# A change to a kernel

A Trainium2 kernel in raw Bass. Each change is traced through the code before it is run; then its result is given, and at the end why.

## The inputs

From the reference program:

~~~python
D_MODEL = 1024
BATCH = 1
SEQ = 512
DEPTH = 2
DEC_BATCH = 1
DEC_SEQ = 32
PAST_LEN = 256
CHUNK = 64
Q_BLOCK = 128
N_HEADS = 8
HEAD_DIM = 64
V_DIM = 2 * HEAD_DIM
ATTN_QK = N_HEADS * HEAD_DIM
ATTN_V = N_HEADS * V_DIM
D_LRU = D_MODEL
LRU_BLOCKS = 16
LRU_BW = D_LRU // LRU_BLOCKS
CONV_W = 4
LRU_C = 8.0
D_FF = 4 * D_MODEL
EPS = 1e-6
NEG = -1e30
IN_SIZES = (ATTN_QK, ATTN_QK, ATTN_QK, ATTN_QK, ATTN_V, D_LRU, D_LRU, D_MODEL, D_MODEL)
D_IN = 4 * ATTN_QK + ATTN_V + 2 * D_LRU + 2 * D_MODEL
kernel_name = "hybrid_diffattn_rglru_streaming_step"
_drawn_inputs = setup_inputs
def setup_inputs(seed: int = 0) -> dict:
    key = jax.random.key(seed)
    ks = jax.random.split(key, 32)
    f32 = jnp.float32
    nrm = lambda k, s, sc: jax.random.normal(k, s, f32) * sc
    gain = lambda k, s: 1.0 + 0.05 * jax.random.normal(k, s, f32)
    u = jax.random.uniform(ks[20], (DEPTH, D_LRU), f32, 0.9, 0.999)
    a_base = u ** (1.0 / LRU_C)
    lru_lambda = jnp.log(a_base) - jnp.log1p(-a_base)
    return {
        'x_prompt': nrm(ks[0], (BATCH, SEQ, D_MODEL), 1.0),
        'x_sample': nrm(ks[1], (DEC_BATCH, DEC_SEQ, D_MODEL), 1.0),
        'cache_k': nrm(ks[2], (DEPTH, DEC_BATCH, PAST_LEN, 2 * N_HEADS, HEAD_DIM), 1.0),
        'cache_v': nrm(ks[3], (DEPTH, DEC_BATCH, PAST_LEN, N_HEADS, V_DIM), 1.0),
        'state_conv': nrm(ks[4], (DEPTH, DEC_BATCH, CONV_W - 1, D_LRU), 1.0),
        'state_lru': nrm(ks[5], (DEPTH, DEC_BATCH, D_LRU), 0.5),
        'w_in': nrm(ks[6], (DEPTH, D_MODEL, D_IN), D_MODEL ** -0.5),
        'lambda_q1': nrm(ks[7], (DEPTH, HEAD_DIM), 0.1),
        'lambda_k1': nrm(ks[8], (DEPTH, HEAD_DIM), 0.1),
        'lambda_q2': nrm(ks[9], (DEPTH, HEAD_DIM), 0.1),
        'lambda_k2': nrm(ks[10], (DEPTH, HEAD_DIM), 0.1),
        'g_sub': gain(ks[11], (DEPTH, V_DIM)),
        'conv_w': nrm(ks[12], (DEPTH, CONV_W, D_LRU), CONV_W ** -0.5),
        'conv_b': nrm(ks[13], (DEPTH, D_LRU), 0.01),
        'w_rg': nrm(ks[14], (DEPTH, LRU_BLOCKS, LRU_BW, LRU_BW), LRU_BW ** -0.5),
        'b_rg': nrm(ks[15], (DEPTH, D_LRU), 0.01),
        'w_ig': nrm(ks[16], (DEPTH, LRU_BLOCKS, LRU_BW, LRU_BW), LRU_BW ** -0.5),
        'b_ig': nrm(ks[17], (DEPTH, D_LRU), 0.01),
        'lru_lambda': lru_lambda,
        'w_branch_attn': nrm(ks[18], (DEPTH, ATTN_V, D_MODEL), ATTN_V ** -0.5),
        'w_branch_lru': nrm(ks[19], (DEPTH, D_LRU, D_MODEL), D_LRU ** -0.5),
        'w_out': nrm(ks[21], (DEPTH, D_MODEL, D_MODEL), D_MODEL ** -0.5),
        'w_up': nrm(ks[22], (DEPTH, D_MODEL, D_FF), D_MODEL ** -0.5),
        'w_down': nrm(ks[23], (DEPTH, D_FF, D_MODEL), D_FF ** -0.5),
        'g_mix_pre': gain(ks[24], (DEPTH, D_MODEL)),
        'g_mix_post': gain(ks[25], (DEPTH, D_MODEL)),
        'g_mlp_pre': gain(ks[26], (DEPTH, D_MODEL)),
        'g_mlp_post': gain(ks[27], (DEPTH, D_MODEL)),
    }
def setup_inputs(seed=0):
    import zlib
    import numpy as np
    out = dict(_drawn_inputs(seed))
    spreads = {}
    factors = {'lambda_q2': 3.328, 'b_rg': 29.665, 'b_ig': 8.0}
    for name, (base, spread) in spreads.items():
        noise = np.random.default_rng([zlib.crc32(name.encode()), seed]).standard_normal(out[name].shape)
        drawn = base * np.exp(spread * noise) if base else spread * noise
        out[name] = __import__('jax').numpy.asarray(drawn.astype(out[name].dtype))
    for name, factor in factors.items():
        out[name] = (out[name] * factor).astype(out[name].dtype)
    return out
~~~

## The kernel

This version passes the check below. Parts that the changes do not touch are left out, as marked.

~~~python
import math
from contextlib import ExitStack
import concourse.bass as bass
from concourse import mybir
P = 128
ALU = mybir.AluOpType
ACT = mybir.ActivationFunctionType
F32 = mybir.dt.float32
F32R = mybir.dt.float32r
EPS = 1e-6
NHEAD = 8
HD = 64
# ... lines 13 to 23 left out
LW = 548
LH = LW // 2
# ... lines 26 to 29 left out
(R_GPRE, R_GPOST, R_MPRE, R_MPOST, R_CW, R_CB, R_BR, R_BI, R_LAM, R_SC, R_SL) = (0, 1, 2, 3, 4, 8, 9, 10, 11, 12, 15)
NEG_DIST = 2.6e32
HW = (288, 256)
HC = (slice(0, 288), slice(288, 544))
# ... lines 34 to 40 left out
def need(eng, sem, value, first=False):
    if first or isinstance(value, int) and value <= 0:
        return
    eng.wait_ge(sem, value)
# ... lines 45 to 55 left out
def hybrid_encoder(nc, A, out):
    DEPTH = A["w_in"].shape[0]
    with ExitStack() as ctx:
# ... lines 59 to 72 left out
            return o
        def sb(name, shape, dt=F32):
            size = 4
            for s in shape[1:]:
                size *= s
            return at(name, shape, dt, room(size))
        def sem(name):
            return ctx.enter_context(nc.semaphore(name))
        TILE = NT * 4
        X = sb("X", [P, KT, NT])
        W_RAW_AT = room(WR * KT * P * 4)
        w_raw = at("w_raw", [P, WR, KT, P], F32, W_RAW_AT)
        w_lo = at("w_lo", [P, WR, KT, P], F32R, W_RAW_AT)
        W_HI_AT = room(2 * KT * P * 4)
        S_AT = room(14592)
        w_hi = at("w_hi", [P, 5, KT, P], F32R, W_HI_AT)
        ident = sb("ident", [P, P])
        ones = sb("ones", [P, P])
        bias_p = sb("bias_p", [P, 2, NP_])
        bias_s = sb("bias_s", [NS, 2, NKS])
        par = sb("par", [P, KT, 32])
        first_gain = sb("first_gain", [P, KT])
        gs = sb("gs", [P, 2])
        neg_lam = sb("neg_lam", [P, 2])
        eps_col = sb("eps_col", [P, 1])
        warm = sb("warm", [P, 1])
        rs_tok = sb("rs_tok", [P, 5])
        mx = sb("mx", [P, 2, 4])
        neg_mx = sb("neg_mx", [P, 2, 4])
        lsum = sb("lsum", [P, 2, 4])
        rl = sb("rl", [P, 2, 4])
# ... lines 104 to 110 stand in the diff
        h_lo = at("h_lo", [P, KT, NT], F32R, H_AT + KT * TILE)
        l_hi = at("l_hi", [P, KT, NT], F32R, H_AT)
        m_hi = at("m_hi", [P, KT, NT], F32R, H_AT + KT * TILE)
        BIG = room(4 * KT * TILE)
        O = at("O", [P, KT, NT], F32, BIG)
        o_lo = at("o_lo", [P, KT, NT], F32R, BIG)
        L = at("L", [P, KT, NT], F32, BIG + KT * TILE)
        l_lo = at("l_lo", [P, KT, NT], F32R, BIG + KT * TILE)
        GA = at("GA", [P, KT, NT], F32, BIG + 2 * KT * TILE)
        m_lo = at("m_lo", [P, KT, NT], F32R, BIG + 2 * KT * TILE)
        qk_hi = at("qk_hi", [P, 4, NT], F32R, BIG + 3 * KT * TILE)
        qk_lo = at("qk_lo", [P, 4, NT], F32R, BIG + 3 * KT * TILE + 4 * TILE)
        GB = at("GB", [P, KT, NT], F32, BIG + 3 * KT * TILE)
        u_hi = at("u_hi", [P, 16, NT], F32R, BIG)
        u_lo = at("u_lo", [P, 16, NT], F32R, BIG + 16 * TILE)
        V_AT = room(5 * 256 * 4 * 2 + 8192)
        v_hi = at("v_hi", [P, 5, 2, VD], F32R, V_AT)
        v_lo = at("v_lo", [P, 5, 2, VD], F32R, V_AT + 5120)
        pk_hi = at("pk_hi", [P, 2, PAST], F32R, V_AT + 10240)
        pk_lo = at("pk_lo", [P, 2, PAST], F32R, V_AT + 12288)
        pv_hi = at("pv_hi", [P, 2, 2 * VD], F32R, V_AT + 14336)
        pv_lo = at("pv_lo", [P, 2, 2 * VD], F32R, V_AT + 16384)
        o_hi = at("o_hi", [P, KT, NT], F32R, V_AT)
        Y = at("Y", [P, KT, NT], F32, V_AT)
        s1 = at("s1", [P, 1792], F32, S_AT)
        s2 = at("s2", [P, 1024], F32, S_AT + 7168)
        pt_lo = at("pt_lo", [P, 1024], F32R, S_AT + 10496)
        stage = at("stage", [P, 2, 5, P], F32, S_AT + 4096)
        sq_o = at("sq_o", [P, NT], F32, S_AT + 9216)
        rr_end = at("rr_end", [P, NT], F32, S_AT + 9216 + TILE)
        R_AT = room(7 * 552 * 4)
        U = at("U", [P, 2, 552], F32, R_AT)
        o_ = R_AT + 2 * 552 * 4
        uc, tr, aa, ti, tm = (at(n, [P, LW], F32, o_ + i * 552 * 4) for i, n in enumerate(["uc", "tr", "aa", "ti", "tm"]))
# ... lines 145 to 159 left out
        gain_row = at("gain_row", [KT, P], F32, BIG + 7 * 4096 + 1024)
        y_out = at("y_out", [P, 5, 2, 512], F32, BIG)
        last_t = at("last_t", [P, P], F32, BIG + 5 * 4096)
        PJ = ctx.enter_context(nc.psum_tensor("PJ", [P, 2, 2, 512], F32))
        PX = ctx.enter_context(nc.psum_tensor("PX", [P, 4, 512], F32))
        w_landed = [sem(f"w_landed{i}") for i in range(WR + 1)]
        w_hi_ready, w_lo_ready, tile_done, evacuated = map(sem, ("w_hi_ready", "w_lo_ready", "tile_done", "evacuated"))
        x_landed = [sem(f"x_landed{g}") for g in range(5)]
        par_landed, lam_landed, gain_landed, gain_turned, gain_ready = map(sem, ("par_landed", "lam_landed", "gain_landed", "gain_turned", "gain_ready"))
        small_landed, x_in_act, x_in_dve = map(sem, ("small_landed", "x_in_act", "x_in_dve"))
        const_step, ident_ready = sem("const_step"), sem("ident_ready")
        lambda_chain, param_chain = sem("lambda_chain"), sem("param_chain")
        x_turned, par_turned, par_step, lam_step, lam_act = map(
            sem, ("x_turned", "par_turned", "par_step", "lam_step", "lam_act"))
        h_hi_ready, h_lo_ready, x_squared, x_summed, x_ssq, x_rs = map(
            sem, ("h_hi_ready", "h_lo_ready", "x_squared", "x_summed", "x_ssq", "x_rs"))
        y_squared, y_summed, y_ssq, y_rs, y_scaled, x_new = map(
            sem, ("y_squared", "y_summed", "y_ssq", "y_rs", "y_scaled", "x_new"))
        half_done, half_evacuated, first_halves_out, xsq_ready = map(
            sem, ("half_done", "half_evacuated", "first_halves_out", "xsq_ready"))
        rs_turned, rs_tok_ready = sem("rs_turned"), sem("rs_tok_ready")
        qk_hi_ready, qk_lo_ready, k_turned, k_staged = map(sem, ("qk_hi_ready", "qk_lo_ready", "k_turned", "k_staged"))
        v_bank_done, v_hi_ready, v_lo_ready = sem("v_bank_done"), sem("v_hi_ready"), sem("v_lo_ready")
        stored = [sem("stored0"), sem("stored1")]
        v_stored = sem("v_stored")
        past_landed, past_turned, pk_hi_ready, pk_lo_ready, pv_hi_ready, pv_lo_ready = map(
            sem, ("past_landed", "past_turned", "pk_hi_ready", "pk_lo_ready", "pv_hi_ready", "pv_lo_ready"))
        bias_ready, scores_done, biased, max_ready, exp_done, norm_step, p_ready = map(
            sem, ("bias_ready", "scores_done", "biased", "max_ready", "exp_done", "norm_step", "p_ready"))
        p_turned, pt_hi_ready, pt_lo_ready, pv_done, o_placed = map(
# ... lines 190 to 197 stand in the diff
        f_gained, half_trio = sem("f_gained"), sem("half_trio")
        out_turned, last_turned, last_placed, out_stored = map(sem, ("out_turned", "last_turned", "last_placed", "out_stored"))
        out_placed, out_placed_dve = sem("out_placed"), sem("out_placed_dve")
        last_stored = sem("last_stored")
        def own_wait(eng):
            eng.nop(nofuse=True)
        def out_bank(grp, half):
            if grp in (1, 2):
                return PX[:, 2, :] if (grp, half) == (1, 0) else PJ[:, 1, 0, :] if (grp, half) == (1, 1) else PX[:, 3 * half, :]
            if grp == 3:
                return PX[:, 1, :] if half == 0 else PJ[:, 1, 1, :]
            return PJ[:, 0, half, :]
        def raw(n):
            return first_raw[:] if n.slot == WR else w_raw[:, n.slot, :, :]
        def low(n):
            return first_lo if n.slot == WR else w_lo[:, n.slot, :, :]
        def mixer_tile(l, first, r, j):
            return TileNo(TL * l + first + 4 * r + j, j, deep=True, apart=2 * l + 1)
        def pair_tile(l, p, i):
            n = TL * l + 12 * p + i
            if p == 0 and i == 0:
                return TileNo(n, WR, WR, 0, apart=2 * l)
            if p == 0 and i < 5:
                return TileNo(n, i % WR, i % WR, 0, apart=2 * l + 1)
            hi = 2 if i == 5 else (i + p + (i > 5)) % 2
            return TileNo(n, i % WR, hi, n - (2 if i in (5, 6, 7) else 1), apart=2 * l + 1)
        def gate_b_tile(l, i):
            if i < 2:
                return TileNo(TL * l + T_GB + i, i, apart=2 * l + 1)
            return TileNo(TL * l + T_GB + i, i % WR, deep=True, apart=2 * l + 1)
# ... lines 228 to 246 left out
        def cols(g):
            return slice(0, P) if g == 0 else slice(NS + P * (g - 1), NS + P * g)
# ... lines 249 to 261 left out
        def turned_block(t, i, kt):
            qs = Q_ORDER[UNITS[t][0]]
            w, n = (NS, 3) if qs == 0 else (P, qs)
            return slice(w * (n * i + kt), w * (n * i + kt) + w)
# ... lines 266 to 296 left out
        def pre_gain(S, k):
            return first_gain[:, k:k + 1] if S == 0 else gain(S // 2, k, R_MPRE if S % 2 else R_GPRE)
        def x_bank(g, b):
            return PX[:, b, :] if g == 4 else PX[:, 2 + b, :] if g == 3 else PJ[:, g - 1, b, :]
        def gain(l, k, row):
            return par[:, k, 16 * l + row:16 * l + row + 1]
        SMALL = [(row, name) for row, name in (
            (R_GPRE, "g_mix_pre"), (R_GPOST, "g_mix_post"), (R_MPRE, "g_mlp_pre"), (R_MPOST, "g_mlp_post"),
            (R_CB, "conv_b"), (R_BR, "b_rg"), (R_BI, "b_ig"), (R_LAM, "lru_lambda"), (R_SL, "state_lru"))]
# ... lines 306 to 317 left out
        def _(sp):
# ... lines 319 to 326 left out
            def load_early(n, source):
                need(sp, tile_done, n.value - 2 * WR + 1)
# ... lines 329 to 331 left out
            def load_layer(l):
# ... lines 333 to 342 left out
                sp.wait_ge(lru_step, 12 * 8 * (l + 1))
# ... lines 344 to 358 left out
            for i in range(WR + 1):
                load_apart(pair_tile(0, 0, i), pair_source(0, 0, i))
                if i == 1:
                    load_x(3)
                    load_x(4)
            for l in range(DEPTH):
                load_layer(l)
                if l < DEPTH - 1:
                    sp.wait_ge(x_ssq, 3 * l + 3)
                    load_apart(pair_tile(l + 1, 0, 0), pair_source(l + 1, 0, 0))
                    load_early(pair_tile(l + 1, 0, WR), pair_source(l + 1, 0, WR))
                    for i in range(1, WR):
                        load(pair_tile(l + 1, 0, i), pair_source(l + 1, 0, i))
            for g in range(5):
                sp.wait_ge(out_placed, 2 * g + 2 if g < 3 else g + 4)
                need(sp, out_placed_dve, g - 2)
                to = out["y_sample"][0] if g == 0 else out["y_prompt"][0, P * (g - 1):P * g, :]
                sp.dma_start(to, y_out[0:NS if g == 0 else P, g, :, :].rearrange("p a b -> p (a b)")).then_inc(out_stored, 16)
            sp.wait_ge(out_stored, 16 * 5)
        @block.gpsimd
        def _(pool):
            pool.memset(ident[:], 0.0).then_inc(const_step, 1)
            pool.wait_ge(const_step, 1)
            pool.affine_select(out=ident[:], in_=ident[:], compare_op=ALU.not_equal, fill=1.0, base=0,
                               pattern=[[-1, P]], channel_multiplier=1).then_inc(ident_ready, 1)
            pool.iota(bias_p[:, 1, :], [[-1, NP_]], base=NP_ - P, channel_multiplier=1,
                      allow_small_or_imprecise_dtypes=True).then_inc(const_step, 1)
            pool.iota(bias_s[:, 1, :], [[-1, NKS]], base=PAST, channel_multiplier=1,
                      allow_small_or_imprecise_dtypes=True).then_inc(const_step, 1)
            for row, name in SMALL[4:]:
                load_small(pool, row, name, small_landed)
# ... lines 390 to 396 stand in the diff
                with nc.allow_non_contiguous_dma(reason="128 values"):
# ... lines 398 to 410 stand in the diff
                need(pool, past_turned, g, first=p == 0)
                need(pool, pv_lo_ready, g, first=p == 0)
                if p > 0:
                    need(pool, lru_step, 24 * (g - 1), first=p == 1)
                elif l > 0:
                    pool.wait_ge(x_new, x_whole(2 * l))
                else:
                    pool.wait_ge(x_in_dve, 5)
                own_wait(pool)
                for m in range(2):
                    pool.dma_start(pk_raw[:, :, m, :], A["cache_k"][l, 0].rearrange("(a t) (m h) d -> m t a (h d)", t=P, m=2)[m][
                        :, :, P * p:P * p + P]).then_inc(past_landed, 16)
                pool.dma_start(pv_raw[:], A["cache_v"][l, 0].rearrange("(a t) h d -> t a (h d)", t=P)[
                    :, :, 256 * p:256 * p + 256]).then_inc(past_landed, 16)
            def past_lo(g):
                pool.wait_ge(pv_hi_ready, g + 1)
                pool.tensor_tensor(pv_lo[:], pv_raw[:], pv_hi[:].bitcast(F32), ALU.subtract).then_inc(pv_lo_ready, 1)
            def store_k(l, p, m):
                g = 4 * l + p
                pool.wait_ge(k_staged, 2 * g + m + 1)
                c = 512 * m + P * p
                own_wait(pool)
                pool.dma_start(out["prompt_k"][l, 0].rearrange("(g t) h d -> t g (h d)", t=P)[:, :, c:c + P],
                               stage[:, m, 1:5, :]).then_inc(stored[m], 16)
                pool.dma_start(out["sample_k"][l, 0].rearrange("t h d -> t (h d)")[:, c:c + P], stage[0:NS, m, 0, :]).then_inc(stored[m], 16)
            def store_v(l, p):
                n = TL * l + 12 * p
                pool.wait_ge(evacuated, n + 5)
                own_wait(pool)
                pool.dma_start(out["prompt_v"][l, 0].rearrange("(g t) h d -> t g (h d)", t=P)[:, :, 256 * p:256 * p + 256],
                               v_rows_at(p)).then_inc(v_stored, 16)
# ... lines 442 to 484 left out
        def _(pe):
# ... lines 486 to 492 left out
            def gemm(n, src, k0, buf, free, first=True, end=True, ks=range(KT), waits=None):
                if ks[0] == 0:
                    tile_in(n)
                    need(pe, evacuated, free)
# ... lines 497 to 571 left out
                        if h == 1 or k >= 4:
                            mm = half_gemm(n2, H, 0, trio_bank(2, h), h, later)
                        if h == 1 and k == KT - 1:
                            mm.then_inc(tile_done, 1)
                        if S == 0 and h == 0 and k in (0, 2):
                            turn_x(3 + k // 2)
                        if S == 0 and h == 0 and k == KT - 1:
                            turn_par()
                        if S == 0 and h == 1 and k == 5:
                            pe.wait_ge(par_step, 1)
                        if h == 0 and k == 1 and S > 0:
                            y_half_sum((S - 1) // 2, (S - 1) % 2, 1)
                        if h == 1 and S % 2 == 0 and k < 4:
                            x_sums(l, 0, (2 * k, 2 * k + 1))
                        if h == 1 and S % 2 == 0 and k >= 5:
                            x_sums(l, 1, (2 * k - 10, 2 * k - 9))
            def fourth(S, n):
                tile_in(n)
                pe.wait_ge(first_halves_out, S + 1)
                half_gemm(n, H, 0, trio_bank(1, 0), 0, range(0, 4))
                if S % 2 == 0:
                    x_sums(S // 2, 1, (6, 7))
                half_gemm(n, H, 0, trio_bank(1, 0), 0, range(4, 8))
                pe.wait_ge(evacuated, n.value - 1)
                half_gemm(n, H, 0, trio_bank(1, 1), 1, range(KT)).then_inc(tile_done, 1)
            def ones_sum(src, bank=0):
                for half in range(2):
                    mm = pe.matmul(PX[:, bank + half, 0:HT], ones[:], src[:, HT * half:HT * half + HT], start=True, stop=True)
                return mm
            def gates(l, p, u):
                g2 = 2 * (4 * l + p) + u
# ... lines 603 to 612 stand in the diff
                pe.wait_ge(lru_act, 5 * g2 + 2)
                ones_sum(sq_o, 2).then_inc(o_ssq, 1)
            def turn_k(l, p, m):
                g = 4 * l + p
                n = TileNo(TL * l, 0) + 12 * p + 2 + m
                pe.wait_ge(evacuated, n.value + 1)
                need(pe, k_staged, 2 * g + m, first=p + m == 0)
                if p > 0:
                    pe.wait_ge(lru_act, 10 * g - 9 + 5 * m)
                for grp in range(5):
                    o = PX[:, 1, 0:P] if grp == 0 else PX[:, 0, P * (grp - 1):P * grp]
                    mm = pe.transpose(o, T[:, m % 2, cols(grp)], ident[:])
                mm.then_inc(k_turned, 1)
            def turn_past(l, p):
                g = 4 * l + p
                pe.wait_ge(past_landed, 48 * (g + 1))
                need(pe, pt_lo_ready, NU * g, first=p == 0)
                for m in range(2):
                    for a in range(2):
                        mm = pe.transpose(PX[:, 2, 256 * m + P * a:256 * m + P * a + P], pk_raw[:, a, m, :], ident[:])
                mm.then_inc(past_turned, 1)
            def v_groups(l, p, grps):
                n, n1 = pair_tile(l, p, 4), pair_tile(l, p, 5)
                assert n.hi == 0 or n.hi == 1
                his = w_hi[:, n.hi:3:2 - n.hi, :, :]
                los = w_lo[:, n.slot:n.slot + 2, :, :]
                for grp in grps:
                    if grp == 1:
                        tile_in(n1)
                        pe.wait_ge(evacuated, n.value - (3 if p == 0 else 1))
                    if grp == 0:
                        pe.wait_ge(evacuated, n.value)
                    at_ = PJ[:, 1, 0, 0:256] if grp == 0 else PJ[:, 0, (grp - 1) // 2, 256 * ((grp - 1) % 2):][:, 0:256]
                    o = at_.rearrange("p (u c) -> p u c", u=2)
                    for k in range(KT):
                        w = (his[:, :, k, :], los[:, :, k, :])
                        for a, b in ((0, 0), (0, 1), (1, 0)):
                            mm = pe.matmul(o, H[a][:, k, cols(grp)], w[b], start=k == 0 and a + b == 0, stop=k == KT - 1 and a == 1)
                    if grp in (2, 4):
                        mm.then_inc(v_bank_done, 1)
                    if grp == 0:
                        mm.then_inc(tile_done, 2)
            def scores(l, p, s):
# ... lines 656 to 661 left out
                need(pe, biased, 2 * sg, first=p + s == 0)
                QK = (qk_hi, qk_lo)
                PK = (pk_hi, pk_lo)
                R = (slice(0, HD), slice(HD, 2 * HD))
# ... lines 666 to 678 left out
            def turn_p(l, p, t):
# ... lines 680 to 683 left out
                need(pe, pt_lo_ready, NU * g + t, first=p + t == 0)
# ... lines 685 to 699 left out
            def weigh_v(l, p, v):
# ... lines 701 to 705 left out
                need(pe, o_placed, NW * g + v, first=p + v == 0)
                V, PV = (v_hi, v_lo), (pv_hi, pv_lo)
                passes = ((0, 0), (0, 1), (1, 0))
                if v < 2:
                    for kt in range(4):
                        c = slice(0, 2 * P) if kt < 3 else slice(P, 2 * P)
# ... lines 712 to 764 left out
            pe.transpose(PX[:, 1, 0:KT], gain_row[:], ident[0:KT, 0:KT]).then_inc(gain_turned, 1)
            turn_x(2)
            for l in range(DEPTH):
                for p in range(4):
                    g = 4 * l + p
                    n, n1, n2, n3 = (pair_tile(l, p, i) for i in range(4))
                    if p == 0:
                        trio(2 * l, (n, n1, n2))
                        fourth(2 * l, n3)
                        pe.wait_ge(x_rs, 6 * l + 4)
                        for grp in range(5):
                            mm = pe.matmul(PX[:, 0, 2 * grp:2 * grp + 2], rs[:, cols(grp)], ident[:, 0:2], start=True, stop=True)
                        mm.then_inc(rs_turned, 1)
                    else:
                        gemm(n, H, 0, 0, n.value - 1)
                        weigh_v(l, p - 1, NW - 1)
                        turn_past(l, p)
                        gemm(n1, H, 0, 1, n.value)
                        pe.wait_ge(pk_lo_ready, g + 1)
                        gates(l, p - 1, 0)
                        gemm(n2, H, 0, 0, n.value + 1)
                        sub_ssq(l, p - 1, 0)
                        gemm(n3, H, 0, 1, n.value + 2, ks=range(0, 4))
                        turn_k(l, p, 0)
                        gemm(n3, H, 0, 1, n.value + 2, ks=range(4, 8))
                    v_groups(l, p, (1,))
                    if p > 0:
                        pe.wait_ge(o_rs, 4 * g - 3)
                        pe.wait_ge(k_staged, 2 * g + 1)
                        gates(l, p - 1, 1)
                    if p == 0:
                        pe.wait_ge(rs_tok_ready, l + 1)
                        turn_k(l, p, 0)
                    v_groups(l, p, (2,))
                    turn_k(l, p, 1)
                    v_groups(l, p, (3,))
                    if p == 0:
                        turn_past(l, p)
                    else:
                        sub_ssq(l, p - 1, 1)
                    v_groups(l, p, (4, 0))
                    for j in range(12):
                        i = pair_tile(l, p, 6 + j // 2)
                        gemm(i, H, 0, i.slot % 2, i.value - 1, ks=range(4 * (j % 2), 4 * (j % 2) + 4))
                        if j in WEIGH_AT:
                            weigh_v(l, p, WEIGH_AT[j])
                        if j < 10:
                            scores(l, p, j)
                        if j in TURN_AT:
                            turn_p(l, p, TURN_AT[j])
                g = 4 * l + 3
                for i in range(8):
                    n = gate_b_tile(l, i)
                    gemm(n, H, 0, n.slot % 2, n.value - 1)
                    if i == 0:
                        weigh_v(l, 3, NW - 1)
                        pe.wait_ge(o_placed, NW * (g + 1))
                    if i == 1:
                        gates(l, 3, 0)
                    if i == 2:
                        sub_ssq(l, 3, 0)
                    if i == 4:
                        pe.wait_ge(o_rs, 2 * (2 * g) + 1)
                        gates(l, 3, 1)
                    if i == 5:
                        sub_ssq(l, 3, 1)
                for first, src, ready in ((T_WA, (o_hi, o_lo), o_lo_ready), (T_WL, (l_hi, l_lo), l_lo_ready)):
                    with pe.Fori(0, KT // 4) as r:
                        for j in range(4):
                            n = mixer_tile(l, first, r, j)
                            gemm(n, src, 0, j % 2, n.value - 1, waits=(ready, 8 * l + 1) if j == 0 else None)
                M = (m_hi, m_lo)
                for i in range(6):
# ... lines 838 to 865 left out
            pe.wait_ge(lru_step, 12 * 8 * DEPTH)
# ... lines 867 to 880 left out
        def _(act):
            def split_hi(n, first=False):
                act.wait_ge(w_landed[n.slot], n.landed())
                need(act, tile_done, n.held, first=first)
# ... lines 885 to 887 left out
            def h_chunk(S, h, c):
# ... lines 889 to 894 left out
                for k in CHUNKS[c]:
                    act.activation(h_hi[:, k, HC[h]], X[:, k, HC[h]], ACT.Copy, scale=pre_gain(S, k)).then_inc(h_hi_ready, 1)
            def x_chunk_square(h, c):
                kk = slice(CHUNKS[c][0], CHUNKS[c][-1] + 1)
                act.activation(Y[:, kk, HC[h]], X[:, kk, HC[h]], ACT.Square).then_inc(xsq_ready, 1)
            def half_log(dst, ssq, value, done, h):
                act.wait_ge(ssq, value)
                act.activation(dst[:, HC[h]], PX[:, h, 0:HW[h]], ACT.Ln, scale=1.0 / (KT * P), bias=eps_col[:, 0:1]).then_inc(done, 1)
            def half_exp(dst, done, count, h):
                act.wait_ge(done, count)
                act.activation(dst[:, HC[h]], dst[:, HC[h]], ACT.Exp, scale=-0.5).then_inc(done, 1)
# ... lines 906 to 912 left out
            def x_square(l, k):
                if k == 0:
                    need(act, x_ssq, 3 * l, first=l == 0)
# ... lines 916 to 920 left out
            def mix_out(l, i, h=None):
# ... lines 922 to 926 left out
                if t == 0:
                    need(act, y_ssq, 4 * l)
                if t > 2:
                    act.wait_ge(y_summed, sums(l, 0) + t - 2)
                to = acc_y[:] if t == 0 else sq[:, t % 2, :]
                if h is None:
                    act.activation(halves(to), proj(n), ACT.Square, scale=0.5).then_inc(y_squared, 1)
                    act.activation(halves(Y[:, i, :]), proj(n), ACT.Copy, scale=gain(l, i, R_GPOST)).then_inc(evacuated, 1)
                else:
                    o = trio_bank(n.slot % 2, h)
                    act.activation(to[:, HC[h]], o, ACT.Square, scale=0.5).then_inc(y_squared, 1)
                    act.activation(Y[:, i, HC[h]], o, ACT.Copy, scale=gain(l, i, R_GPOST)).then_inc(half_evacuated if h == 0 else evacuated, 1)
            def f_square(l, m, h=None):
                t = m if h is None else m + h
                act.wait_ge(f_scaled, 9 * l + t + 1)
                c = slice(0, NT) if h is None else HC[h]
                if t == 0:
                    need(act, y_ssq, 4 * l + 2)
                if t > 2:
                    act.wait_ge(y_summed, sums(l, 1) + t - 2)
                to = acc_y[:] if t == 0 else sq[:, t % 2, :]
                act.activation(to[:, c], Y[:, m, c], ACT.Square).then_inc(y_squared, 1)
                act.activation(Y[:, m, c], Y[:, m, c], ACT.Copy, scale=gain(l, m, R_MPOST)).then_inc(f_gained, 1)
# ... lines 950 to 982 left out
            def stage_k(l, p, m):
                g = 4 * l + p
                act.wait_ge(k_turned, 2 * g + m + 1)
                need(act, stored[m], 32 * g, first=p == 0)
                if m == 0:
                    need(act, pv_done, NW * g, first=p == 0)
# ... lines 989 to 1001 left out
            def exponents(l, p, s):
# ... lines 1003 to 1005 left out
                for u in range(2):
                    buf = s1_at(qi, u) if m == 0 else s2_at(qi, u)
                    act.activation(buf, buf, ACT.Exp, bias=neg_mx[0:nr, b, 2 * m + u:2 * m + u + 1], scale=SCALE,
                                   accum_out=lsum[0:nr, b, 2 * m + u:2 * m + u + 1]).then_inc(exp_done, 1)
            def p_split(l, p, t):
                g = 4 * l + p
                act.wait_ge(p_turned, NU * g + t + 1)
                if t == 0:
                    act.wait_ge(v_stored, 32 * (g + 1))
                    act.wait_ge(v_lo_ready, 2 * g + 2)
                    need(act, pv_done, NW * g, first=p == 0)
                    need(act, lru_step, 24 * g)
                if t == 4:
                    act.wait_ge(pv_done, NW * g + 2)
                act.activation(pt_part(p, t, 0), turned_part(t), ACT.Copy).then_inc(pt_hi_ready, 1)
            def place_o(l, p, v):
                act.wait_ge(pv_done, NW * (4 * l + p) + v + 1)
                if v < 2:
                    act.activation(O[:, 2 * p + v, cols(3).start:cols(4).stop], PX[:, 3, 0:2 * P], ACT.Copy).then_inc(o_placed, 1)
                else:
                    c = slice(cols(1).start, cols(2).stop) if v == 2 else slice(0, NS)
                    act.activation(O[:, 2 * p:2 * p + 2, c], PX[:, 3, 0:2 * (c.stop - c.start)].rearrange("p (u c) -> p u c", u=2),
                                   ACT.Copy).then_inc(o_placed, 1)
            def next_bias(l, p):
                by = 0.25 if p < 3 else 64.0
                act.wait_ge(biased, 20 * (4 * l + p + 1))
                act.activation(bias_p[:], bias_p[:], ACT.Copy, scale=by).then_inc(bias_ready, 1)
                act.activation(bias_s[:], bias_s[:], ACT.Copy, scale=by).then_inc(bias_ready, 1)
            def gelu(l, p, u):
                act.wait_ge(evacuated, TL * l + 12 * p + 8 + u + 1)
                act.wait_ge(v_stored, 32 * (4 * l + p + 1))
                act.activation(L[:, 2 * p + u, :], T[:, u, :], ACT.Gelu_apprx_tanh).then_inc(gelu_done, 1)
            def gate_a(l, p, u):
                act.wait_ge(evacuated, TL * l + 12 * p + 10 + u + 1)
                act.activation(GA[:, 2 * p + u, :], T[:, u, :], ACT.Tanh, scale=0.5).then_inc(ga_done, 1)
            def conv_start(l, p, u):
                g2 = 2 * (4 * l + p) + u
                f = 2 * p + u
                act.wait_ge(evacuated, TL * l + 12 * p + 6 + u + 1)
                need(act, lru_step, 12 * g2 if u == 0 else 12 * g2 - 9, first=p + u == 0)
                act.activation(uc[:], U[:, u, 0:LW], ACT.Identity, scale=gain(l, f, R_CW), bias=gain(l, f, R_CB)).then_inc(conv_first, 1)
# ... lines 1047 to 1058 stand in the diff
                act.activation(tr[:], tr[:], ACT.Tanh, scale=gain(l, f, R_LAM), bias=gain(l, f, R_LAM)).then_inc(lru_act, 1)
            def lru_root(l, p, u):
                g2 = 2 * (4 * l + p) + u
                act.wait_ge(lru_step, 12 * g2 + 2)
                act.activation(tm[:], tm[:], ACT.Sqrt, scale=-1.0).then_inc(lru_act, 1)
            def sub_square(l, p, u):
                g2 = 2 * (4 * l + p) + u
                act.wait_ge(o_placed, NW * (4 * l + p + 1))
                need(act, o_ssq, g2, first=p + u == 0)
                act.activation(sq_o[:], O[:, 2 * p + u, :], ACT.Square).then_inc(o_squared, 1)
            def sub_log(l, p, u):
                g2 = 2 * (4 * l + p) + u
                act.wait_ge(o_ssq, g2 + 1)
                need(act, o_normed, g2, first=p + u == 0)
                act.activation(halves(rr(p)), PX[:, 2:4, 0:HT], ACT.Ln, scale=1.0 / VD, bias=eps_col[:, 0:1]).then_inc(o_rs, 1)
            def sub_exp(l, p, u):
                g2 = 2 * (4 * l + p) + u
                act.wait_ge(o_rs, 2 * g2 + 1)
                act.activation(rr(p), rr(p), ACT.Exp, scale=-0.5).then_inc(o_rs, 1)
            def up_four(l, c, r):
                first = isinstance(r, int) and c == 0
                for j in range(4):
                    n, i = mlp_tile(l, c, 4 * r, j), 4 * r + j
                    if not first:
                        split_hi(n + 2)
                    elif j == 2:
                        split_hi(mlp_tile(l, 0, 4, 1))
                    act.wait_ge(evacuated, n.value + 1)
                    act.activation(T[:, j % 2, :], T[:, j % 2, :], ACT.Square).then_inc(relu2_done, 1)
                    act.wait_ge(relu2_done, 16 * (2 * l + c) + i + 1)
                    if not isinstance(r, int):
# ... lines 1090 to 1141 left out
            act.activation(lsc[:, 1, :], lsc[:, 0, :], ACT.Exp, scale=-1.0).then_inc(lam_act, 1)
# ... lines 1143 to 1150 left out
            for l in range(DEPTH):
# ... lines 1152 to 1211 left out
                for i in range(8):
# ... lines 1213 to 1226 left out
                    act.activation(GB[:, i, :], T[:, i % 2, :], ACT.Tanh, scale=0.5).then_inc(gb_done, 1)
# ... lines 1228 to 1240 left out
                with act.Fori(0, KT // 4) as r:
                    for j in range(4):
# ... lines 1243 to 1246 left out
                        act.wait_ge(lru_step, 12 * (8 * l + i + 1))
# ... lines 1248 to 1268 left out
                for c in range(2):
# ... lines 1270 to 1272 left out
                    if c == 0:
                        down_four(l, c, 0)
                        act.wait_ge(x_ssq, 3 * l + 3)
                        act.activation(halves(r2q[:]), PX[:, 0:2, 0:HT], ACT.Ln, scale=1.0 / (KT * P), bias=eps_col[:, 0:1]).then_inc(x_rs, 1)
                        act.wait_ge(x_rs, 6 * l + 5)
                        act.activation(r2q[:], r2q[:], ACT.Exp, scale=-1.0).then_inc(x_rs, 1)
# ... lines 1279 to 1298 left out
        def _(dve):
# ... lines 1300 to 1313 left out
            def y_sum(l, s, t, c=slice(0, NT)):
# ... lines 1315 to 1318 left out
            def x_chunk(l, s, h, c):
                Y_ = 2 * l + s
                kk = slice(CHUNKS[c][0], CHUNKS[c][-1] + 1)
# ... lines 1322 to 1399 left out
            def qk_tile(l, p, i):
                g = 4 * l + p
                if i < 2:
                    need(dve, ga_done, 2 * g - 1 + i, first=p == 0)
# ... lines 1404 to 1432 left out
            def u_tile(l, p, u):
                g2 = 2 * (4 * l + p) + u
# ... lines 1435 to 1456 left out
            def bias_max(l, p, s):
# ... lines 1458 to 1461 left out
                if s == 0:
# ... lines 1463 to 1465 left out
                    need(dve, o_ssq, 2 * g, first=p == 0)
                    need(dve, p_turned, NU * g, first=p == 0)
                    need(dve, pv_done, NW * g, first=p == 0)
                if m == 0 and qi > 1:
                    dve.wait_ge(p_turned, NU * g + (1, 2, 4)[qi - 2])
                need(dve, p_ready, 10 * g + 2 * qi - 2 * (1 - m), first=p == 0 and s < 3)
                dve.wait_ge(scores_done, sg + 1)
                own_wait(dve)
                for u in range(2):
                    dve.tensor_tensor_reduce(out=s1_at(qi, u) if m == 0 else s2_at(qi, u), in0=PX[0:nr, u, 0:w],
                                             in1=bias_s[:, u, :] if nr == NS else bias_p[:, u, NP_ - w:NP_],
                                             scale=1.0, scalar=-3.0e38, op0=ALU.add, op1=ALU.max,
# ... lines 1478 to 1502 left out
            def conv(l, p, u):
                g2, f = 2 * (4 * l + p) + u, 2 * p + u
                dve.wait_ge(conv_first, g2 + 1)
                for j in range(1, CW):
                    if j > 1:
                        dve.wait_ge(conv_step, 3 * g2 + j - 1)
                    dve.scalar_tensor_tensor(out=uc[:], in0=U[:, u, j:j + LW], scalar=gain(l, f, R_CW + j), in1=uc[:],
                                             op0=ALU.mult, op1=ALU.add).then_inc(conv_step, 1)
            def lru_a(l, p, u):
                g2 = 2 * (4 * l + p) + u
                need(dve, lru_step, 12 * g2, first=p + u == 0)
                dve.wait_ge(lru_act, 5 * g2 + 3)
                dve.tensor_tensor(tm[:], aa[:], aa[:], ALU.mult).then_inc(lru_step, 1)
                dve.wait_ge(lru_act, 5 * g2 + 4)
                dve.wait_ge(lru_step, 12 * g2 + 1)
                dve.scalar_tensor_tensor(out=tm[:], in0=tm[:], scalar=1.0, in1=tr[:], op0=ALU.add, op1=ALU.mult).then_inc(lru_step, 1)
                dve.scalar_tensor_tensor(out=ti[:], in0=ti[:], scalar=1.0, in1=uc[:], op0=ALU.add, op1=ALU.mult).then_inc(lru_step, 1)
            def lru_b(l, p, u):
                g2, f = 2 * (4 * l + p) + u, 2 * p + u
                dve.wait_ge(lru_act, 5 * g2 + 5)
                dve.wait_ge(lru_step, 12 * g2 + 3)
                dve.scalar_tensor_tensor(out=ti[:], in0=ti[:], scalar=0.5, in1=tm[:], op0=ALU.mult, op1=ALU.mult).then_inc(lru_step, 1)
                dve.wait_ge(lru_step, 12 * g2 + 4)
                dve.tensor_tensor_scan(tm[:, 0:NS], aa[:, 0:NS], ti[:, 0:NS], gain(l, f, R_SL), ALU.mult, ALU.add).then_inc(lru_step, 1)
                dve.tensor_tensor_scan(tm[:, PR:PR + NP_], aa[:, PR:PR + NP_], ti[:, PR:PR + NP_], 0.0, ALU.mult, ALU.add).then_inc(lru_step, 1)
                dve.wait_ge(gelu_done, g2 + 1)
                dve.wait_ge(lru_step, 12 * g2 + 6)
                dve.tensor_tensor(L[:, f, 0:NS], L[:, f, 0:NS], tm[:, 0:NS], ALU.mult).then_inc(lru_step, 1)
                dve.tensor_tensor(L[:, f, NS:NT], L[:, f, NS:NT], tm[:, PR:PR + NP_], ALU.mult).then_inc(lru_step, 1)
                dve.tensor_copy(last[:, l, 0:3, f], U[:, u, 547:550]).then_inc(lru_step, 1)
                dve.tensor_copy(last[:, l, 3:6, f], U[:, u, NS:NS + 3]).then_inc(lru_step, 1)
                dve.tensor_copy(last[:, l, 6:7, f], tm[:, PR + NP_ - 1:PR + NP_]).then_inc(lru_step, 1)
                dve.tensor_copy(last[:, l, 7:8, f], tm[:, NS - 1:NS]).then_inc(lru_step, 1)
            def sub_norm(l, p, u):
                g2 = 2 * (4 * l + p) + u
                f = 2 * p + u
                dve.wait_ge(o_rs, 2 * g2 + 2)
# ... lines 1540 to 1559 left out
            def f_tile(l, m):
                n = mlp_tile(l, 1, 16 + 2 * m - 2 * (m % 2), 2 * (m % 2))
                dve.wait_ge(tile_done, n.value + 2)
                for half in range(2):
                    cl = slice(HT * half, HT * half + HT)
# ... lines 1565 to 1569 left out
            def down_four(l, c, r):
                for j in range(2):
# ... lines 1572 to 1574 left out
                    if c == 0:
                        dve.wait_ge(tile_done, n.value + 2)
                        for half in range(2):
                            cl = slice(HT * half, HT * half + HT)
# ... lines 1579 to 1639 left out
            for l in range(DEPTH):
                dve.tensor_scalar(par[:, :, 16 * l + R_BR:16 * l + R_BR + 2], par[:, :, 16 * l + R_BR:16 * l + R_BR + 2], 0.5, None, ALU.mult)
# ... lines 1642 to 1657 left out
            for l in range(DEPTH):
                for j in range(2):
                    i = dve.tensor_tensor_reduce(out=lprod[:], in0=lq[:, l, 2 * j, :], in1=lq[:, l, 2 * j + 1, :], scale=1.0, scalar=0.0,
# ... lines 1661 to 1852 left out
~~~

## The check

Each version is built for the chip and then run in the instruction-level simulator with its race detector on. The run must end, and the outputs must be finite and agree with the reference within bounds. A version can fail by a data race, a semaphore race, a deadlock, NaN or inf, wrong values, a read of memory that it has not written, or a refusal by the build. The simulator fills memory that was never written with NaN and refuses most reads of bytes that still belong to an earlier tile.

## Change 1, to the kernel above

~~~diff
--- before.py
+++ after.py
@@ -104,7 +104,7 @@
         rl2 = sb("rl2", [P, 2, 2])
         rs = sb("rs", [P, NT])
         last = sb("last", [P, 2, 8, KT])
-        w_gate = sb("w_gate", [P, 2, 2, P])
+        w_gate = sb("w_gate", [P, 2, P])
         T = sb("T", [P, 2, NT])
         H_AT = room(2 * KT * TILE)
         h_hi = at("h_hi", [P, KT, NT], F32R, H_AT)
@@ -190,8 +190,8 @@
             sem, ("p_turned", "pt_hi_ready", "pt_lo_ready", "pv_done", "o_placed"))
         o_squared, o_ssq, o_rs, o_normed, o_hi_ready, o_lo_ready = map(
             sem, ("o_squared", "o_ssq", "o_rs", "o_normed", "o_hi_ready", "o_lo_ready"))
-        wg_zero, wg_landed, hist_ready, conv_first, conv_step, gates_done, lru_act, lru_step = map(
-            sem, ("wg_zero", "wg_landed", "hist_ready", "conv_first", "conv_step", "gates_done", "lru_act", "lru_step"))
+        wg_landed, hist_ready, conv_first, conv_step, gates_done, lru_act, lru_step = map(
+            sem, ("wg_landed", "hist_ready", "conv_first", "conv_step", "gates_done", "lru_act", "lru_step"))
         gelu_done, ga_done, gb_done, l_hi_ready, l_lo_ready, b_scaled, m_hi_ready, m_lo_ready = map(
             sem, ("gelu_done", "ga_done", "gb_done", "l_hi_ready", "l_lo_ready", "b_scaled", "m_hi_ready", "m_lo_ready"))
         relu2_done, u_hi_ready, u_lo_ready, f_scaled = map(sem, ("relu2_done", "u_hi_ready", "u_lo_ready", "f_scaled"))
@@ -390,7 +390,6 @@
             for l in range(DEPTH):
                 pool.dma_start(rows[16 * l + R_CW:16 * l + R_CW + 4, :], A["conv_w"][l]).then_inc(small_landed, 16)
                 pool.dma_start(rows[16 * l + R_SC:16 * l + R_SC + 3, :], A["state_conv"][l, 0]).then_inc(small_landed, 16)
-            pool.memset(w_gate[:], 0.0).then_inc(wg_zero, 1)
             for l in range(DEPTH):
                 for j, name in enumerate(("lambda_q1", "lambda_k1", "lambda_q2", "lambda_k2")):
                     pool.dma_start(lq[:, l, j, :], A[name][l].partition_broadcast(P)).then_inc(lam_landed, 16)
@@ -398,13 +397,12 @@
                     pool.dma_start(gs[:, l:l + 1], A["g_sub"][l].rearrange("(p o) -> p o", o=1)).then_inc(lam_landed, 16)
             def load_gate_weights(l, p):
                 g = 4 * l + p
-                need(pool, wg_zero, 1)
-                need(pool, gates_done, 2 * g, first=p == 0)
+                need(pool, gates_done, 4 * g, first=p == 0)
                 own_wait(pool)
                 for u in range(2):
                     for j, name in enumerate(("w_rg", "w_ig")):
                         for b in range(2):
-                            pool.dma_start(w_gate[64 * b:64 * b + 64, u, j, 64 * b:64 * b + 64],
+                            pool.dma_start(w_gate[64 * b:64 * b + 64, u, 64 * (j ^ b):64 * (j ^ b) + 64],
                                            A[name][l, 4 * p + 2 * u + b]).then_inc(wg_landed, 16)
             def load_past(l, p):
                 g = 4 * l + p
@@ -603,10 +601,12 @@
                 pe.wait_ge(wg_landed, 16 * 8 * (4 * l + p + 1))
                 pe.wait_ge(conv_step, 3 * g2 + 3)
                 need(pe, lru_act, 5 * g2, first=p + u == 0)
-                for j in range(2):
-                    for half in range(2):
-                        mm = pe.matmul(PX[:, 2 * j + half, 0:LH], w_gate[:, u, j, :], uc[:, LH * half:LH * half + LH], start=True, stop=True)
-                mm.then_inc(gates_done, 1)
+                for half in range(2):
+                    for b in range(2):
+                        rows_ = slice(64 * b, 64 * b + 64)
+                        mm = pe.matmul(PX[:, 2 * b + half, 0:LH], w_gate[rows_, u, :], uc[rows_, LH * half:LH * half + LH], start=True, stop=True)
+                        if half == 1:
+                            mm.then_inc(gates_done, 1)
             def sub_ssq(l, p, u):
                 g2 = 2 * (4 * l + p) + u
                 pe.wait_ge(o_squared, g2 + 1)
@@ -1047,12 +1047,15 @@
             def gate_acts(l, p, u):
                 g2 = 2 * (4 * l + p) + u
                 f = 2 * p + u
-                act.wait_ge(gates_done, g2 + 1)
+                act.wait_ge(gates_done, 2 * g2 + 2)
                 need(act, lru_step, 12 * g2, first=p + u == 0)
                 need(act, pv_lo_ready, 4 * l + p + 2 if p < 3 else 0)
                 for j, t in enumerate((tr, ti)):
-                    act.activation(t[:].rearrange("p (a b) -> p a b", a=2), PX[:, 2 * j:2 * j + 2, 0:LH], ACT.Tanh, scale=0.5,
-                                   bias=gain(l, f, R_BR + j)).then_inc(lru_act, 1)
+                    for b in range(2):
+                        to, of = slice(64 * b, 64 * b + 64), slice(64 * (j ^ b), 64 * (j ^ b) + 64)
+                        i = act.activation(t[to, :].rearrange("p (a b) -> p a b", a=2), PX[of, 2 * b:2 * b + 2, 0:LH], ACT.Tanh, scale=0.5,
+                                           bias=gain(l, f, R_BR + j)[to, :])
+                    i.then_inc(lru_act, 1)
                 act.wait_ge(lru_act, 5 * g2 + 1)
                 act.activation(aa[:], tr[:], ACT.Exp, scale=gain(l, f, R_LAM), bias=gain(l, f, R_LAM)).then_inc(lru_act, 1)
                 act.wait_ge(lru_act, 5 * g2 + 3)
~~~

### Trace

1. The diff, hunk by hunk.
- `w_gate` goes from `[P, 2, 2, P]` to `[P, 2, P]`, 2048 to 1024 bytes a partition.
- Semaphore `wg_zero` leaves the list.
- `pool.memset(w_gate[:], 0.0)` is removed.
- `load_gate_weights`: the `wg_zero` wait goes, the `gates_done` wait becomes `4 * g`, the destination becomes rows `64*b`, columns `64*(j ^ b)`.
- `gates`: four matmuls of 64 contraction rows into `PX` bank `2*b + half`; `gates_done` rises on both matmuls with `half == 1`.
- `gate_acts`: waits `gates_done >= 2*g2 + 2`; four Tanh activations on 64 partitions, reading `PX[of, 2b:2b+2]` and writing `t[to]`; `lru_act` rises on the `b = 1` one.

2. Is every byte of `w_gate` written without the memset? For each u the four DMAs land at (j=0,b=0) rows 0-63, columns 0-63; (0,1) rows 64-127, columns 64-127; (1,0) rows 0-63, columns 64-127; (1,1) rows 64-127, columns 0-63. All four quarters are covered and none twice. Eight DMAs give 128 per g, which matches `pe.wait_ge(wg_landed, 16 * 8 * (4 * l + p + 1))`: 128, 256, up to 1024 at g=7. The next load is issued only after `gates_done >= 4*g`, so that total cannot be filled by later DMAs. The only wait lost with the memset is `need(pool, wg_zero, 1)`, which ordered the memset before the DMAs and nothing else that is printed.

3. Values. Matmul b computes `w_gate[rows_, u, :].T @ uc[rows_, ...]`, shape [128, 274], since `LH = 274`, inside one bank of 512. For b=0, output partitions 0-63 hold the r gate of block 0 and partitions 64-127 the i gate of block 0, in banks 0 and 1. For b=1, partitions 0-63 hold the i gate of block 1 and 64-127 the r gate, in banks 2 and 3. The activations: (j=0,b=0) reads `PX[0:64, 0:2]` into `tr[0:64]`; (0,1) reads `PX[64:128, 2:4]` into `tr[64:128]`; (1,0) reads `PX[64:128, 0:2]` into `ti[0:64]`; (1,1) reads `PX[0:64, 2:4]` into `ti[64:128]`. Each is the right gate of the right block, and `gain(l, f, R_BR + j)[to, :]` gives the bias of the destination channels. The algebra equals the old block-diagonal product.

4. Operand legality. Both matmul operands start at partition 0 or 64 together, and the output starts at partition 0. The Trainium skill, TensorE: Matmul & The Clock Gate, requires the tile position to follow these start partitions, one of 0/32/64/96, which holds. The two `ti` activations read from partition 64 and write from 0, and the reverse, with the bias on the output side. For ScalarE the Trainium skill does not say whether input and output may start on different partitions. This stays an open build risk, with 64 partitions on starts of 0 and 64.

5. Do two row tiles write one bank together? The Trainium skill, PSUM — Partial Sum Buffer, states that different row tiles may not access one bank at once. Issue order: rows 0-63 to bank 0, rows 64-127 to bank 2, rows 0-63 to bank 1, rows 64-127 to bank 3. Each row tile has its own banks inside the group. Neighbours: full-array matmuls into `PJ` (`gemm`, `v_groups`) before and after, on other banks. The later `ones_sum(sq_o, 2)` into banks 2 and 3 sits behind `pe.wait_ge(lru_act, 5 * g2 + 2)`.

6. Counts of `gates_done`. Each call now adds 2. For g2=0: increments to 1 (bank 1 matmul) and 2 (bank 3 matmul); ScalarE waits for 2. For g2=1 it waits for 4, for g2=7 16, for g2=15 32, the final total. Pool: g=1 waits 4, which is both calls of g=0; g=3 waits 12; g=7 waits 28. At g=4, `first=p == 0` skips the wait as before; what orders that load is in the left-out call site and does not depend on the count.

7. Does the wait for 2 cover the `half == 0` matmuls, which carry no increment? The count of 2 needs both increments, so both row tiles have finished their `half == 1` matmul. Each `half == 0` matmul is an earlier matmul of the same row tile. The TensorE page also states that matmuls end in program order, so banks 0 and 2 are complete. Can a different increment meet the wait? The value 3 comes only from the next `gates` call, behind `need(pe, lru_act, 5 * g2)`, which follows the activations of this call. No wait uses an odd value, so the order of the two increments within a call does not matter.

8. Counts of `lru_act`. Per g2: j=0 gives +1, j=1 +2, Exp +3, Tanh +4, Sqrt +5, still five, matching `5 * g2`. The `b = 0` activations carry no increment. Are their writes covered? `act.wait_ge(lru_act, 5 * g2 + 1)` precedes the read of all of `tr`; the increment sits on the (0,1) activation and the (0,0) one is just ahead of it. The PSUM page states the ScalarE queue is strict FIFO, and both instructions have the same size; it does not spell out completion order. The printed passing code rests on the same-engine chain too, as in `mix_out`, where `evacuated` on the Copy frees the bank read by the Square before it; that case is a read, this one a write. `ti[0:64]` is read by VectorE after `lru_act >= 5*g2 + 4`, which follows two explicit ScalarE waits.

9. PSUM release after the reads. Banks 0-1 are now read last by (1,0) and banks 2-3 by (1,1). Formerly banks 0-1 were free at `5*g2 + 1`; now they are free at `5*g2 + 2`. Does any printed writer rely on +1? `turn_k` writes banks 0 and 1 behind `lru_act >= 10*g - 9 + 5*m`. With g=1, m=0 this is 1, and `gates(l, 0, 0)` has g2=0, so it is exactly `5*g2 + 1`. For m=0 TensorE has already passed `sub_ssq(l, p-1, 0)` with its wait for `5*g2 + 2`, so that case closes.

10. The case m=1. Order: `gates(l, p-1, 1)`, `v_groups (2,)`, `turn_k(l, p, 1)`, `v_groups (3,)`, then `sub_ssq(l, p-1, 1)`. For g=1 the call has g2=1, and `turn_k` waits `lru_act >= 6`, which is `5*1 + 1`, the end of the (0,1) activation. The (1,0) activation then reads `PX[64:128, 0:2, 0:274]`, while the transposes write `PX[:, 1, 0:P]` and `PX[:, 0, ...]`. The other waits: `evacuated >= n.value + 1` is 16 and `k_staged >= 3` was passed before `gates`. The incrementers of `evacuated` for tile 15 are left out; that tile's `gemm` precedes `gates`, and no printed line ties it to `lru_act` 7. The same gap recurs at g=2 (wait 16, needed 17), g=3 (26, 27) and g=5, 6, 7.

11. Weighing. Coverage, values and counts hold. The constant `- 9` in `turn_k` still frees banks 0-1 after the first increment, while the change moves a read of those banks after it. The read by (1,0) and the transposes of `turn_k(0, 1, 1)` are unordered on every schedule. The partition shift of step 4 could be refused earlier, but that is only possible. The forecast is a data race on `PX` banks 0-1.

Verdict before the run: it fails with a data race (chance of passing: 7 in 100).

### Result

The version failed with a data race.

~~~text
PsumBankConflict: PSUM bank conflict (core 0): PE WRITE(PX) and the earlier Activation READ(PX) both use PSUM bank 5, partitions 64-95, and nothing orders them: the earlier instruction is Activation instruction #135 and engine PE is only synchronized with Activation instructions through #134.
Prior Instruction I-15753 : ACT Activation out=[dt.float32@ti_106_set:[[548, 64], [1, 548]]] in=[dt.float32@PX_set+131072:[[2048, 64], [512, 2], [1, 274]], dt.float32@par_57_set+42:[[256, 64], [1, 1]], 0.5, 0] func=ActivationFunctionType.Tanh 
Current Instruction I-3214 :  PE Matmult wait:S[lru_act]>=6 out=[dt.float32@PX_set+512:[[2048, 128], [1, 128]]] in=[dt.float32@ident_53_set:[[128, 128], [1, 128]], dt.float32@T_72_set+544:[[1088, 128], [1, 128]]] start_tensor_calc=True stop_tensor_calc=True is_transpose=True tile_size=(128, 128) tile_position=(0, 0) 
~~~

## Trying a fix

Step 10 found this fault: the transpose waiting `lru_act>=6` writes `PX_set+512`, bank 1 of `PX` (reported as bank 5), while Activation #135, the `ti` read from partition 64, raises nothing. The next activation's increment, `5 * g2 + 2`, is the first that covers it, so `turn_k` needs one count more.

~~~diff
--- before.py
+++ after.py
@@ -619,5 +619,5 @@
                 need(pe, k_staged, 2 * g + m, first=p + m == 0)
                 if p > 0:
-                    pe.wait_ge(lru_act, 10 * g - 9 + 5 * m)
+                    pe.wait_ge(lru_act, 10 * g - 8 + 5 * m)
                 for grp in range(5):
                     o = PX[:, 1, 0:P] if grp == 0 else PX[:, 0, P * (grp - 1):P * grp]
~~~

For m=1, g2 is 2g-1 and the new count 10g-3 equals `5 * g2 + 2`; for m=0 it is 10g-8, already awaited by `sub_ssq`. At g=1 the m=1 wait becomes 7, raised by the last Tanh on `ti`, which needs nothing from this `turn_k`, so no deadlock appears. Later `scores` matmuls follow `turn_k` on TensorE. Left-out waits on `gates_done` or `lru_act`, and the shifted partitions at runtime, are the remaining risk. Chance of passing: 86 in 100.

The patched version passed the check.

The run confirms the patch under the check; it was not run on a chip. The patch cures the fault: at m=1 the wait rises to `5 * g2 + 2`, the first counted increment after the read. At m=0 it adds nothing beyond `sub_ssq`. It gives up the overlap of the m=1 transposes with both `ti` activations, and keeps the whole change. No printed line shows another place to mend.

## Why change 1 failed

The deciding rule comes from the Trainium skill, PSUM — Partial Sum Buffer: a TensorE write and a ScalarE read on one bank and quadrant at once raise `PSUM_COLLISION` and return wrong data. A chip would be harmed whenever the two overlap (not run).

Before the change the `j = 0` activation was the only gate read of banks 0 and 1 and carried the first increment, so `10 * g - 9 + 5 * m` sufficed.

The trace in hindsight. The forecast was right, and steps 9 and 10 decided it.

Step 10 rested on left-out incrementers of `evacuated`; the message shows that they add no order that covers the read. Step 2 says that the next load is issued only after `gates_done >= 4*g`, but at g=4 `first=p == 0` skips that wait, as step 6 notes. What orders that load stands in the left-out call site.

The doubt of step 4 is settled for the build, which accepted the partition-shifted activations; on a chip this is not run. The patched version keeps those activations and the uncounted `b = 0` ones of step 8, so the check accepts both.

To carry over. When a change alters which instruction reads which PSUM bank, or in what order, find the last reader of each bank and recount every wait that lets another engine use the bank again, including waits in functions the diff does not touch. An unchanged total of increments does not show that such a wait still covers the last reader.
